# A change to a kernel

A Trainium2 kernel in Tile for eight cores. Each change is traced through the code before it is run; then its result is given, and at the end why.

## The inputs

From the reference program:

~~~python
D_MODEL = 1024
BATCH = 1
SEQ = 1024
DEPTH = 1
GRID_W = 64
CTX_LEN = 256
EPS = 1e-6
RG_WIDTH = D_MODEL
RG_BLOCKS = 16
RG_BLOCK = RG_WIDTH // RG_BLOCKS
RG_C = 8.0
CONV_W = 4
CONV_PAD_LEFT = 2
ML_WIDTH = D_MODEL
ML_HEADS = 4
ML_HEAD_DIM = ML_WIDTH // ML_HEADS
ML_QKV_BLOCK = 4
ML_CHUNK = 64
N_IN = 2 * RG_WIDTH + 2 * ML_WIDTH + 2 * D_MODEL
D_FF = int(math.ceil(8 * D_MODEL / 3 / 256)) * 256
kernel_name = "hybrid_rglru_mlstm_dit_block"
~~~

## The kernel

This version passes the check below. Parts that the changes do not touch are left out, as marked.

~~~python
from contextlib import ExitStack
import ml_dtypes
import numpy as np
import concourse.bass as bass
import concourse.tile as tile
from concourse import mybir
BF = mybir.dt.bfloat16
F32 = mybir.dt.float32
FR = mybir.dt.float32r
AF = mybir.ActivationFunctionType
ALU = mybir.AluOpType
AX = mybir.AxisListType
# ... lines 13 to 17 left out
NEG = -1.0e30
NJ = 11
D_FF = 2816
def input_shard_spec():
# ... lines 22 to 31 left out
        "ml_norm_g": (None, ALL),
        "ml_skip": (None, ALL),
# ... lines 34 to 41 stand in the diff
        f32[d, :, 0:128] = ok
        f32[d, 127 if d == 0 else 0, 128:256] = 1.0
        p = np.array([0, 1] + [2 + n for n in range(8)]) if d == 0 else np.array([1, 0] + [9 - n for n in range(8)])
        before = p[:, None] < p[None, :]
# ... lines 46 to 53 stand in the diff
    sb[:, 128:256] = 1.0
    sb[:, 256:288] = (i[:, None] // 4) == np.arange(32)[None, :]
    return f32.reshape(256, -1), b16.reshape(256, -1).astype(bf), idf, sb.astype(bf)
def kernel(tc, ins, outs):
    nc = tc.nc
    V, S, P, T, Y = nc.vector, nc.scalar, nc.gpsimd, nc.tensor, nc.sync
    pid = nc.partition_id()
    d = pid % 2
    par = (pid // 2) * 2 + (1 - d)
# ... lines 63 to 68 left out
    with es:
        ps = es.enter_context(tc.psum_pool(name="ps", bufs=8))
        K = es.enter_context(tc.sbuf_pool(name="keep", bufs=1))
        es.enter_context(tc.manual_schedule(engines={ET.PE, ET.Activation, ET.DVE, ET.Pool}))
        A = es.enter_context(tc.sbuf_pool(name="arena", bufs=1))
        def bank(dt=F32, shape=None):
            return ps.tile(shape or [128, 512], dt, name="bank", tag="bank")
        def at(kb, shape, dt, name, bufs=None):
            return A.tile(shape, dt, name=name, offset=int(kb * 1024), bufs=bufs)
        def exchange(dst, src, stream, **pat):
            with tc.collective(replica_groups=GROUP, shared_outs=[dst], sems=1, stream=stream) as cc:
                (r,) = cc.sems
                inc = cc.remote_dma_broadcast_einops(dst, src, remote_sem=r, **pat)
                cc.wait_inc(r, inc, acquire=[dst])
        hp = pid // 2
        cst = K.tile([128, 288], BF, name="cst")
        S.dma_start(out=cst[:], in_=t_cs[:, :])
        identb, onesb, bmask = cst[:, 0:128], cst[:, 128:256], cst[:, 256:288]
# ... lines 87 to 92 left out
        rgw = at(41, [128, 2, 2, 128], BF, "rgw")
        V.memset(rgw[:], 0.0)
        epsf = K.tile([128, 1], F32, name="epsf")
        V.memset(epsf[:], EPS)
        ss = K.tile([128, 3], F32, name="ss")
        V.memset(ss[:], 1.0)
        onesf = K.tile([128, 128], F32, name="onesf")
        V.memset(onesf[:], 1.0)
        S.dma_start(out=va[0:8, :], in_=ins["c"][0].rearrange("(k p) -> k p", p=128))
# ... lines 102 to 108 stand in the diff
        wmv = ins["w_mod"][0].rearrange("(k p) n -> p k n", p=128)
        Y.dma_start(out=wmA[:], in_=wmv[:, :, bass.ds(pid * 256, 256)])
        Y.dma_start(out=va[16:18, :], in_=ins["b_mod"][0, bass.ds(pid * 256, 256)].rearrange("(k p) -> k p", p=128))
        Y.dma_start(out=va[18:26, :], in_=ins["norm1_g"][0].rearrange("(k p) -> k p", p=128))
        xa = at(0, [128, 10, 1024], BF, "xa")
        win = ins["w_in"][0].rearrange("(k p) n -> p k n", p=128)
        w1 = at(28, [128, 8, 256], BF, "w1")
        identf = K.tile([128, 128], F32, name="identf")
        for s in range(10):
            if s == 2:
                Y.dma_start(out=identf[:], in_=t_ci[:, :])
            if s == 4:
                Y.dma_start(out=w1[:], in_=win[:, :, bass.ds(hp * 256 + 2048, 256)])
            Y.dma_start(out=xa[:, s, :], in_=xv[8 * s : 8 * s + 8, :, :] if s < 8 else ins["ctx"][0, 128 * (s - 8) : 128 * (s - 7), :])
        w1r = at(156.25, [128, 8, 128], BF, "w1r")
        Y.dma_start(out=w1r[:], in_=win[:, :, bass.ds(pid * 128, 128)])
        Y.dma_start(out=vb[19:21, :], in_=ins["rg_lambda"][0])
        for b in range(2):
            Y.dma_start(out=vb[4 + 4 * b : 8 + 4 * b, :], in_=ins["ml_conv_w"][0, :, bass.ds(hp * 256 + b * 128, 128)])
        Y.dma_start(out=vb[13:15, :], in_=ins["ml_conv_b"][0, bass.ds(hp * 256, 256)].rearrange("(b n) -> b n", b=2))
# ... lines 129 to 135 left out
        for q, nm in enumerate(("ml_wq", "ml_wk", "ml_wv")):
            Y.dma_start(out=w4[:, q], in_=ins[nm][0, bass.ds(hp * 64, 64)].rearrange("(b n) i o -> (n i) b o", b=2))
        wgt = K.tile([128, 2, 2, 3, 2, 4], BF, name="wgt")
        for g, nm in enumerate(("ml_wi", "ml_wf")):
            for q in range(2):
                for b in range(2):
                    Y.dma_start(
                        out=wgt[:, g, q, :, b],
                        in_=ins[nm][0, q].rearrange("(q r) h -> r q h", q=3)[bass.ds(hp * 256 + 128 * b, 128)],
                    )
        for g, nm in enumerate(("rg_wa", "rg_wx")):
            for b in range(2):
                Y.dma_start(
                    out=rgw[b * 64 : b * 64 + 64, :, g, b * 64 : b * 64 + 64],
                    in_=ins[nm][0, :, b].rearrange("d i o -> i d o"),
                )
# ... lines 152 to 160 stand in the diff
        Y.dma_start(out=va2[12:20, :], in_=ins["final_norm_g"][:].rearrange("(k p) -> k p", p=128))
        ub = at(136, [128, 2, 1288], FR, "ub")
        rb = at(188.5, [128, 1288], BF, "rb")
        z8 = K.tile([128, 8], F32, name="z8")
        P.memset(z8[:], 0.0)
        for t in (ub[:, 0], ub[:, 1], rb[:]):
            P.tensor_copy(t[:, 0:2], z8[:, 0:2])
            P.tensor_copy(t[:, 1026:1029], z8[:, 0:3])
            P.tensor_copy(t[:, 1285:1288], z8[:, 0:3])
        pv = bank(BF, [128, 128])
        T.transpose(pv[:], va[:], identb)
        junk = at(173.25, [128, 1024], BF, "junk")
        V.scalar_tensor_tensor(junk[:], x_t[:], 1.0, x_t[:], op0=ALU.mult, op1=ALU.mult, accum_out=ss[:, 0:1])
# ... lines 174 to 176 left out
        S.activation(sil[:].rearrange("p k c -> p c k"), vA[:, 0:16].rearrange("p (c k) -> p c k", c=2), AF.Silu)
        mmine = K.tile([128, 5], F32, name="mmine")
        rs = mmine[:, 4:5]
        S.activation(rs, ss[:, 0:1], AF.Sqrt, scale=1.0 / 1024, bias=epsf[:])
# ... lines 181 to 192 left out
        gat32 = at(48, [128, 8, 1280], FR, "gat32")
        gat = at(88, [128, 8, 1280], BF, "gat")
        def xtile(s):
            pt = bank(BF, [128, 8, 128])
            for k in range(8):
                T.transpose(pt[:, k, :], xa[:, s, k * 128 : k * 128 + 128], identb)
            (V.tensor_copy if s % 2 else S.copy)(gat32[:, :, 128 * s : 128 * s + 128], pt[:])
# ... lines 200 to 203 left out
        P.dma_start(out=wmB[:], in_=wmv[:, :, bass.ds(pid * 512 + 2048, 512)])
        w2 = at(108, [128, 8, 4, 128], BF, "w2")
# ... lines 206 to 212 left out
        g1n, g2n, gfn = vA[:, 18:26], vA[:, 36:44], vA[:, 44:52]
        s1 = K.tile([128, 8, 2], F32, name="s1")
        for c in range(2):
            V.scalar_tensor_tensor(s1[:, :, c], mv[:, 8:16, c], 1.0, g1n, op0=ALU.add, op1=ALU.mult)
        shb = K.tile([128, 8, 2], BF, name="shb")
        wl = at(116, [128, 8, 384], FR, "wl")
        wc = at(128, [128, 8, 256], FR, "wc")
        wcr = at(169.25, [128, 8, 128], FR, "wcr")
# ... lines 221 to 226 left out
        rsb = at(183.5, [128, 1280], F32, "rsb")
# ... lines 228 to 232 left out
        pb = bank()
# ... lines 234 to 236 left out
        bias = K.tile([128, 3, 2], F32, name="bias")
        V.tensor_copy(bias[:, 0:2], pb[:, 0:4].rearrange("p (j c) -> p j c", c=2))
        def gat_scale(eng, k):
            eng.tensor_tensor(gat[:, k, :], gat32[:, k, :], rsb[:], op=ALU.mult)
        def evac(o, hh):
            n = 256 if hh == 2 else 512
            t = at(191.25, [128, 512], F32, "ev", bufs=2)
            V.tensor_tensor(t[:, 0:n], o[:, 0:n], rsb[:, 512 * hh : 512 * hh + n], op=ALU.mult)
            return t[:, 0:n]
        def proj(b, hh):
            n = 256 if hh == 2 else 512
            o = bank()
            for k in range(8):
                w = wl[:, k, b * 128 : b * 128 + 128] if hh < 2 else wc[:, k, b * 128 : b * 128 + 128] if b < 2 else wcr[:, k, :]
                T.matmul(o[:, 0:n], w, gat32[:, k, 512 * hh : 512 * hh + n], start=(k == 0), stop=(k == 7))
            t = evac(o, hh)
            bi = bias[:, b, (1 if hh == 2 else 0) : (2 if hh == 2 else 1)]
            if hh == 2:
                dst = ub[:, b, 1029:1285] if b < 2 else rb[:, 1029:1285]
                S.activation(dst, t, AF.Identity, bias=bi)
            elif b < 2:
                S.activation(ub[:, b, 2 + 512 * hh : 2 + 512 * hh + 512], t, AF.Identity, bias=bi)
            else:
                dst = rb[:, 2:1026].rearrange("p (r c) -> p c r", c=64)[:, 32 * hh : 32 * hh + 32, :]
                S.activation(dst, t.rearrange("p (c r) -> p c r", r=16), AF.Identity, bias=bi)
        proj(0, 0)
        for s in range(6, 8):
# ... lines 264 to 324 stand in the diff
                        None,
# ... lines 326 to 355 stand in the diff
            if len(sent) > 1:
                tc.add_manual_dep(
# ... lines 358 to 360 left out
        def mat(kb, nm, name):
            t = at(kb, [128, 8, 1024], BF, name)
            for h in range(4):
# ... lines 364 to 370 stand in the diff
            for g in range(2):
                bulk(t[:, :, g, :], fsrc[:, :, g * D_FF + 256 * j : g * D_FF + 256 * j + 256])
            wfi[j] = t
        gofs = [8, 16, 24, 32, 40, 112]
        wfo = {}
        def ffn_out(j):
            n = 4 if j < 5 else 2
            t = at(gofs[j], [128, n, 1024], BF, f"wfo{j}")
            for a in range(0, n, 2):
                r0 = 512 * j + 128 * a
# ... lines 381 to 387 stand in the diff
            for j in range(4):
                T.matmul(o[:, 0:n], cdr[:, j, :] if i == 0 else cdm[:, i - 1, j, :], buf[:, base + j : base + j + n], start=(j == 0), stop=(j == 3))
# ... lines 390 to 413 stand in the diff
        gpm = K.tile([128, 8, 10, 2], F32, name="gpm")
# ... lines 415 to 430 stand in the diff
                T.matmul(pb2[:, 2 * b : 2 * b + 2], w2[:, k, b, :], shb[:, k, :], start=(k == 0), stop=(k == 7))
# ... lines 432 to 436 left out
        thr = [big[:, 0, :], big[:, 2, :]]
        thi = [big[:, 1, :], big[:, 3, :]]
# ... lines 439 to 450 stand in the diff
        xs = at(130.5, [128, 1024], BF, "xs")
        P.tensor_scalar(xs[:], xcb[:].rearrange("p b t -> p (b t)")[:, bass.ds(d * 1280 + 256, 1024)], ngh[:, 1:2], None, op0=ALU.mult)
        kw = at(178.4375, [128, 10, 256], BF, "kw")
        def do_qt(b, hh):
            o = bank()
            T.matmul(o[:], mqk[:, b, :], xc[:, b, 256 + 512 * hh : 768 + 512 * hh], start=True, stop=True)
            V.tensor_copy(qt[:, b, 512 * hh : 512 * hh + 512], o[:])
        def do_vx(cc):
# ... lines 459 to 467 stand in the diff
                c = 2 * cc + c2
# ... lines 469 to 495 stand in the diff
        fx = K.tile([128, 10], F32, name="fx")
# ... lines 497 to 504 stand in the diff
        S.activation(dum[:], epsf[:], AF.Exp)
        li = K.tile([128, 10], F32, name="li")
# ... lines 507 to 518 stand in the diff
        totb = K.tile([10, 128], F32, name="totb")
        V.tensor_copy(totb[:], o[0:10, 0:128])
        do_vx(0)
        o2 = bank()
        T.matmul(o2[:, 0:10], tri, lf[:], start=True, stop=False)
        T.matmul(o2[:, 0:10], totb[:], bef, start=False, stop=True)
        xrb = at(132.5, [128, 1280], BF, "xrb")
        for seg in (2, 0, 1):
            o, n = conv(rb[:], 0, seg)
            p0 = segpos[seg]
            S.activation(xrb[:, p0 : p0 + n], o[:, 0:n], AF.Identity, bias=rgcb)
        Bc = K.tile([128, 10], F32, name="Bc")
# ... lines 531 to 557 stand in the diff
        V.tensor_scalar(Mp[:], Mp[:], 0.0, None, op0=ALU.max)
        Mi = K.tile([128, 10], F32, name="Mi")
        V.tensor_tensor(Mi[:], Mp[:], Mend[:], op=ALU.max)
        Mt = K.tile([128, 10], F32, name="Mt")
        V.tensor_tensor(Mt[:], Mp[:], Ml[:], op=ALU.max)
        nMt = K.tile([128, 10], F32, name="nMt")
        V.tensor_scalar(nMt[:], Mt[:], -1.0, None, op0=ALU.mult)
        D = K.tile([128, 4, 10], F32, name="D")
        V.tensor_tensor(D[:, 1], Gc[:], Mi[:], op=ALU.subtract)
        V.tensor_tensor(D[:, 0], Mp[:], Mt[:], op=ALU.subtract)
# ... lines 568 to 587 stand in the diff
            for n in range(4):
                c = 2 + 4 * hh + n
                S.activation(W[:, 4 * hh + n, :], o[:, n * 128 : (n + 1) * 128], AF.Exp, bias=Gc[:, c : c + 1])
            sc = bank()
            for n in range(4):
                c = 4 * hh + n
                for b in range(2):
                    T.matmul(
                        sc[:, n * 128 : (n + 1) * 128],
                        xc[:, b, 256 + c * 128 : 256 + (c + 1) * 128],
                        qt[:, b, c * 128 : (c + 1) * 128],
# ... lines 599 to 637 stand in the diff
            Cp, Cn = Cs[(i + 1) % 2], Cs[i % 2]
            if i < 9:
                for b in range(2):
                    o = bank()
                    T.matmul(o[:, 0:257], kwf[:, bass.ds(n * 256 + b * 128, 128)], vxf[:, bass.ds(n * 257, 257)], start=True, stop=True)
                    if i == 0:
                        V.tensor_copy(Cn[:, b, :], o[:, 0:257])
                    else:
                        V.scalar_tensor_tensor(Cn[:, b, :], Cp[:, b, :], D[:, 3, bass.ds(n, 1)], o[:, 0:257], op0=ALU.mult, op1=ALU.add)
            if i >= 2:
                m = n - 2
                oi = bank()
                T.matmul(oi[:, 0:257], PTf[:, bass.ds(m * 128, 128)], vxf[:, bass.ds(n * 257, 257)], start=True, stop=False)
                for b in range(2):
                    T.matmul(oi[:, 0:257], qtb[:, b, bass.ds(m * 128, 128)], Cp[:, b, :], start=False, stop=(b == 1))
                dn = K.tile([128, 1], F32, name="dn", bufs=2)
                V.scalar_tensor_tensor(dn[:], oi[:, 256:257], -1.0, D[:, 2, bass.ds(n, 1)], op0=ALU.mult, op1=ALU.max)
                V.tensor_tensor(dn[:], dn[:], oi[:, 256:257], op=ALU.max)
                V.reciprocal(dn[:], dn[:])
# ... lines 657 to 684 stand in the diff
        V.scalar_tensor_tensor(s2[:], mvB[:, 16:24, 0], 1.0, g2n, op0=ALU.add, op1=ALU.mult)
# ... lines 686 to 696 stand in the diff
        ag = at(177.0, [128, 4, 2], F32, "ag")
# ... lines 698 to 702 left out
        S.activation(hr[:], ag[:, :, 1], AF.Sqrt, bias=epsf[:])
# ... lines 704 to 708 left out
        for h in range(2):
            o = bank(BF, [128, 4, 128])
            for m in range(4):
                mm = 4 * h + m
                T.transpose(o[:, m, :], hn[:, mm // 2, (mm % 2) * 128 : (mm % 2) * 128 + 128], identb)
            V.tensor_tensor(yml[:, 4 * h : 4 * h + 4, :], o[:], bal[:, 4 * h : 4 * h + 4, 0, :], op=ALU.mult)
            V.tensor_tensor(yml[:, 4 * h : 4 * h + 4, :], yml[:, 4 * h : 4 * h + 4, :], bal[:, 4 * h : 4 * h + 4, 1, :], op=ALU.add)
        mix = at(136.0, [128, 8, 128], BF, "mix")
        mrg = at(138.0, [128, 8, 128], F32, "mrg")
        for h in range(2):
            o = bank()
# ... lines 720 to 727 stand in the diff
            o = bank()
            for m in range(4):
                mm = 4 * h + m
# ... lines 731 to 737 stand in the diff
        x1 = at(154.25, [128, 8, 128], F32, "x1")
        sqb = at(158.25, [128, 8, 128], BF, "sqb")
        osum = bank()
        for mm in range(9):
            if mm < 8:
                h, m = divmod(mm, 4)
                if m == 0:
                    o = bank()
                for k in range(8):
                    T.matmul(o[:, m * 128 : (m + 1) * 128], wo[:, k, mm * 128 : (mm + 1) * 128], mix[:, k, :], start=(k == 0), stop=(k == 7))
                V.scalar_tensor_tensor(x1[:, mm, :], o[:, m * 128 : (m + 1) * 128], gate1h[:, mm : mm + 1], xT[:, mm, :], op0=ALU.mult, op1=ALU.add)
                S.activation(sqb[:, mm, :], x1[:, mm, :], AF.Square)
            if mm > 0:
                T.matmul(osum[:, 0:128], onesb, sqb[:, mm - 1, :], start=(mm == 1), stop=(mm == 8))
        ffn_out(3)
        ffn_out(4)
        r2 = at(176.25, [128, 128], F32, "r2")
        S.activation(r2[:], osum[:, 0:128], AF.Sqrt, scale=1.0 / 1024, bias=epsf[:])
        V.reciprocal(r2[:], r2[:])
        hT = at(160.25, [128, 8, 128], BF, "hT")
        for m in range(8):
            z = at(172.75, [128, 128], F32, "z", bufs=3)
            V.scalar_tensor_tensor(z[:], x1[:, m, :], s2[:, m : m + 1], r2[:], op0=ALU.mult, op1=ALU.mult)
            S.activation(hT[:, m, :], z[:], AF.Identity, bias=sh2[:, m : m + 1])
        S.activation(dum[:], epsf[:], AF.Silu)
        act = at(162.25, [128, 2 * NJ, 128], BF, "act")
        for j in range(NJ):
# ... lines 765 to 771 left out
            S.activation(sg[:], o[:, 0:256], AF.Silu)
            V.tensor_tensor(act[:, 2 * j : 2 * j + 2, :].rearrange("p a t -> p (a t)"), sg[:], o[:, 256:512], op=ALU.mult)
        for j in range(6):
            if j not in wfo:
                ffn_out(j)
        S.activation(dum[:], epsf[:], AF.Sqrt)
        x2 = at(168.75, [128, 8, 128], F32, "x2")
# ... lines 779 to 797 stand in the diff
        fin = at(174.25, [128, 1024], BF, "fin")
        V.tensor_scalar(fin[:, 0:512], oT[0][:].rearrange("p a t -> p (a t)"), r3[:], None, op0=ALU.mult)
        S.activation(fin[:, 512:1024], oT[1][:].rearrange("p a t -> p (a t)"), AF.Copy, scale=r3[:])
        oall = at(48, [128, 8, 1024], BF, "oall")
        exchange(oall[:], fin[:], "out", repeat="R p f -> S p R f")
# ... lines 803 to 805 left out
~~~

## The check

Each version is built for the chip and then run in the instruction-level simulator with its race detector on. The run must end, and the outputs must be finite and agree with the reference within bounds. A version can fail by a data race, a semaphore race, a deadlock, NaN or inf, wrong values, a read of memory that it has not written, or a refusal by the build. The simulator fills memory that was never written with NaN and refuses most reads of bytes that still belong to an earlier tile. Tile gives a tile its slot at its first write; tiles of one tag take their slots in the order in which the code first writes them, while other ready work may be reordered; a deadlock over slots is found when the kernel is built.

## Change 1, to the kernel above

~~~diff
--- before.py
+++ after.py
@@ -34,8 +34,8 @@
     }
 def _consts():
     bf = ml_dtypes.bfloat16
-    f32 = np.zeros((2, 128, 128 + 128 + 100 + 10), np.float32)
-    b16 = np.zeros((2, 128, 1024), np.float32)
+    f32 = np.zeros((2, 128, 128 + 128 + 100 + 10 + 2), np.float32)
+    b16 = np.zeros((2, 128, 512), np.float32)
     i = np.arange(128)
     for d in range(2):
         ok = (i[:, None] <= i[None, :]) if d == 0 else (i[:, None] >= i[None, :])
@@ -46,8 +46,8 @@
         f32[d, :, 256:356] = np.where(before.T, 0.0, NEG).reshape(1, 100)
         f32[d, :10, 356:366] = before
         mst = np.where(ok, 0.0, NEG)
-        b16[d, :, 0:512] = np.tile(mst.T, (1, 4))
-        b16[d, :, 512:1024] = np.tile(mst, (1, 4))
+        f32[d, :, 366 + (1 - d)] = NEG
+        b16[d, :, :] = np.tile(mst, (1, 4))
     idf = np.eye(128, dtype=np.float32)
     sb = np.zeros((128, 128 + 128 + 32), np.float32)
     sb[:, 0:128] = np.eye(128)
@@ -102,7 +102,7 @@
         S.dma_start(out=va[8:16, :], in_=ins["c_ctx"][:].rearrange("(k p) -> k p", p=128))
         dum = K.tile([128, 1], F32, name="dum")
         S.activation(dum[:], epsf[:], AF.Silu)
-        x_t = K.tile([128, 1024], BF, name="x_t")
+        x_t = at(175.25, [128, 1024], BF, "x_t")
         xv = ins["x"][0].rearrange("(r c) e -> c r e", c=64)
         Y.dma_start(out=x_t[:], in_=xv[bass.ds(pid * 8, 8), :, :])
         wmA = at(24, [128, 8, 256], BF, "wmA")
@@ -152,9 +152,9 @@
         gbias = K.tile([128, 2], BF, name="gbias")
         Y.dma_start(out=gbias[:, 0:1], in_=ins["ml_bi"][0, 0, :].partition_broadcast(128))
         Y.dma_start(out=gbias[:, 1:2], in_=ins["ml_bf"][0, 0, :].partition_broadcast(128))
-        dcf = at(44, [128, 366], F32, "dcf")
+        dcf = at(44, [128, 368], F32, "dcf")
         Y.dma_start(out=dcf[:], in_=t_cf[bass.ds(d * 128, 128), :])
-        dcb = at(46, [128, 1024], BF, "dcb")
+        dcb = at(46, [128, 512], BF, "dcb")
         Y.dma_start(out=dcb[:], in_=t_cb[bass.ds(d * 128, 128), :])
         Y.dma_start(out=va2[0:4, :], in_=ins["b_mod"][0, bass.ds(pid * 512 + 2048, 512)].rearrange("(k p) -> k p", p=128))
         Y.dma_start(out=va2[4:12, :], in_=ins["norm2_g"][0].rearrange("(k p) -> k p", p=128))
@@ -264,61 +264,34 @@
             xtile(s)
         proj(1, 0)
         for s in range(8, 10):
-            S.activation(junk[:], xa[:, s, :], AF.Square, accum_out=ss[:, s - 7 : s - 6])
+            xtile(s)
+        for k in range(8):
+            S.activation(wc[:, k], w1[:, k], AF.Copy, scale=s1[:, k, 1:2])
+        for s in range(8, 10):
+            V.scalar_tensor_tensor(junk[:], xa[:, s, :], 1.0, xa[:, s, :], op0=ALU.mult, op1=ALU.mult, accum_out=ss[:, s - 7 : s - 6])
         rsc = K.tile([128, 2], F32, name="rsc")
         S.activation(rsc[:], ss[:, 1:3], AF.Sqrt, scale=1.0 / 1024, bias=epsf[:])
         V.reciprocal(rsc[:], rsc[:])
-        for s in range(8, 10):
-            xtile(s)
-        o = bank()
-        for r_ in range(2):
-            T.matmul(o[:, r_ * 128 : (r_ + 1) * 128], rsc[:, r_ : r_ + 1].to_broadcast([128, 128]), identf[:], start=True, stop=True)
-        S.copy(rsb[:, 1024:1280], o[:, 0:256])
-        for k in range(8):
-            S.activation(wc[:, k], w1[:, k], AF.Copy, scale=s1[:, k, 1:2])
-        S.activation(dum[:], epsf[:], AF.Silu)
-        for k in range(5):
-            gat_scale(P, k)
         pvb = bank(BF, [128, 128])
         T.transpose(pvb[:], vb[:], identb)
         vB = K.tile([128, 128], F32, name="vB")
         V.tensor_copy(vB[:], pvb[:])
         rgcb, mlcb = vB[:, 12:13], vB[:, 13:15]
-        proj(0, 1)
-        cdr = at(36, [128, 4, 128], BF, "cdr")
-        cdm = at(32, [128, 2, 4, 128], FR, "cdm")
-        for b in range(2):
-            for j in range(4):
-                V.tensor_scalar(cdm[:, b, j, :], identb, vB[:, 4 + 4 * b + j : 5 + 4 * b + j], None, op0=ALU.mult)
-        proj(1, 1)
         bdn = at(37, [128, 3, 2, 32, 4], BF, "bdn")
         for q in range(3):
             for b in range(2):
-                V.tensor_tensor(
+                P.tensor_tensor(
                     bdn[:, q, b],
                     w4[:, q, b, :].unsqueeze(1).to_broadcast([128, 32, 4]),
                     bmask.unsqueeze(2).to_broadcast([128, 32, 4]),
                     op=ALU.mult,
                 )
         bd = [[bdn[:, q, b].rearrange("p n o -> p (n o)") for b in range(2)] for q in range(3)]
-        proj(0, 2)
-        pb = bank()
-        for k in range(8):
-            T.matmul(pb[:, 0:2], w1r[:, k, :], shb[:, k, :], start=(k == 0), stop=(k == 7))
-        V.tensor_copy(bias[:, 2], pb[:, 0:2])
-        for k in range(8):
-            V.tensor_scalar(wl[:, k, 256:384], w1r[:, k], s1[:, k, 0:1], None, op0=ALU.mult)
-        pbt = bank(BF, [128, 6, 128])
-        for q in range(3):
-            for b in range(2):
-                T.transpose(pbt[:, 2 * q + b, :], bd[q][b], identb)
-        bdt = at(38.5, [128, 6, 128], BF, "bdt")
-        V.tensor_copy(bdt[:], pbt[:])
         wgo = K.tile([128, 3, 2, 4, 2, 2], BF, name="wgo")
         for g in range(2):
             for b in range(2):
                 for q in range(3):
-                    V.tensor_scalar(
+                    P.tensor_scalar(
                         wgo[:, q, b, :, :, g],
                         wgt[:, g, :, q, b].rearrange("p d h -> p h d"),
                         1.0 / 32 if q == 1 else 0.5,
@@ -326,30 +299,55 @@
                         op0=ALU.mult,
                     )
         wgf = wgo[:].rearrange("p q b h d g -> p q b (h d g)")
+        cdr = at(36, [128, 4, 128], BF, "cdr")
+        for j in range(4):
+            P.tensor_scalar(cdr[:, j, :], identb, vB[:, j : j + 1], None, op0=ALU.mult)
+        xT = K.tile([128, 8, 128], BF, name="xT")
+        P.tensor_copy(xT[:], gat32[:, :, bass.ds(pid * 128, 128)])
+        for k in range(6):
+            gat_scale(P, k)
+        proj(0, 1)
+        cdm = at(32, [128, 2, 4, 128], FR, "cdm")
+        for b in range(2):
+            for j in range(4):
+                V.tensor_scalar(cdm[:, b, j, :], identb, vB[:, 4 + 4 * b + j : 5 + 4 * b + j], None, op0=ALU.mult)
+        o = bank()
+        for r_ in range(2):
+            T.matmul(o[:, r_ * 128 : (r_ + 1) * 128], rsc[:, r_ : r_ + 1].to_broadcast([128, 128]), identf[:], start=True, stop=True)
+        S.copy(rsb[:, 1024:1280], o[:, 0:256])
+        S.activation(dum[:], epsf[:], AF.Silu)
+        proj(0, 2)
+        pbt = bank(BF, [128, 6, 128])
+        for q in range(3):
+            for b in range(2):
+                T.transpose(pbt[:, 2 * q + b, :], bd[q][b], identb)
+        bdt = at(38.5, [128, 6, 128], BF, "bdt")
+        V.tensor_copy(bdt[:], pbt[:])
+        proj(1, 1)
+        pb = bank()
+        for k in range(8):
+            T.matmul(pb[:, 0:2], w1r[:, k, :], shb[:, k, :], start=(k == 0), stop=(k == 7))
+        V.tensor_copy(bias[:, 2], pb[:, 0:2])
+        for k in range(8):
+            V.tensor_scalar(wl[:, k, 256:384], w1r[:, k], s1[:, k, 0:1], None, op0=ALU.mult)
         proj(1, 2)
         pg = bank()
         for b in range(2):
             T.matmul(pg[:, 32 * b : 32 * b + 16], bdt[:, b, :], wgf[:, 0, b, :], start=True, stop=False)
             T.matmul(pg[:, 32 * b : 32 * b + 16], bdt[:, 2 + b, :], wgf[:, 1, b, :], start=False, stop=True)
             T.matmul(pg[:, 32 * b + 16 : 32 * b + 32], bdt[:, 4 + b, :], wgf[:, 2, b, :], start=True, stop=True)
-        gxu = K.tile([128, 64], FR, name="gxu")
+        gxu = K.tile([128, 64], BF, name="gxu")
         V.tensor_copy(gxu[:], pg[:, 0:64])
         pqk = bank()
         for b in range(2):
             T.matmul(pqk[:, b * 128 : (b + 1) * 128], bdt[:, b, :], bdt[:, 2 + b, :], start=True, stop=True)
         mqk = at(40, [128, 2, 128], FR, "mqk")
         V.tensor_scalar(mqk[:], pqk[:, 0:256].rearrange("p (b n) -> p b n", b=2), 1.0 / 16, None, op0=ALU.mult)
-        bdv = at(43, [128, 2, 128], FR, "bdv")
-        for b in range(2):
-            V.tensor_copy(bdv[:, b, :], bd[2][b])
-        for j in range(4):
-            V.tensor_scalar(cdr[:, j, :], identb, vB[:, j : j + 1], None, op0=ALU.mult)
-        gbf = K.tile([128, 2], F32, name="gbf")
-        V.tensor_copy(gbf[:], gbias[:])
-        hb = K.tile([128, 4], F32, name="hb")
-        V.tensor_scalar(hb[:], vB[:, 15:19], 0.5, None, op0=ALU.mult)
-        ngh = K.tile([128, 2], F32, name="ngh")
-        V.tensor_scalar(ngh[:], vB[:, 21:23], 0.5, None, op0=ALU.mult)
+        ubb = at(26, [128, 2, 1288], BF, "ubb")
+        V.tensor_copy(ubb[:, 0], ub[:, 0])
+        V.tensor_copy(ubb[:, 1], ub[:, 1])
+        for k in range(8):
+            V.tensor_scalar(wcr[:, k], w1r[:, k], s1[:, k, 1:2], None, op0=ALU.mult)
         sent = []
         def bulk(out, in_):
             t = Y.dma_start(out=out, in_=in_)
@@ -364,7 +362,7 @@
                 bulk(t[:, 2 * h : 2 * h + 2], ins[nm][0].rearrange("(k p) n -> p k n", p=128)[:, 2 * h : 2 * h + 2])
             return t
         fsrc = ins["w_ffn_in"][0].rearrange("(k p) n -> p k n", p=128)
-        fofs = [88, 96, 104, 48, 56, 64, 72, 80, 120, 128, 0]
+        fofs = [48, 56, 64, 72, 80, 88, 96, 104, 120, 128, 0]
         wfi = {}
         def ffn_in(j):
             t = at(fofs[j], [128, 8, 2, 256], BF, f"wfi{j}")
@@ -381,7 +379,6 @@
                 bulk(t[:, a : a + 2, :], ins["w_ffn_out"][0, r0 : r0 + 256, :].rearrange("(a p) n -> p a n", p=128))
             wfo[j] = t
         wbr = mat(0, "w_branch_rg", "wbr")
-        wbm = mat(16, "w_branch_ml", "wbm")
         def conv(buf, i, seg):
             o = bank()
             base, n = (1027, 256) if seg == 2 else (512 * seg, 512)
@@ -390,24 +387,26 @@
             return o, n
         segpos = {0: 256, 1: 768, 2: 0}
         xc = at(146.25, [128, 2, 1280], FR, "xc")
+        xcb = at(156.25, [128, 2, 1280], BF, "xcb")
         def mlconv(b):
             for seg in (2, 0, 1):
                 o, n = conv(ub[:, b], 1 + b, seg)
                 p0 = segpos[seg]
                 S.activation(xc[:, b, p0 : p0 + n], o[:, 0:n], AF.Silu, bias=mlcb[:, b : b + 1])
+        def upos(c):
+            return 1029 + 128 * c if c < 2 else 2 + 128 * (c - 2)
         def gate_half(part):
             pgt = bank()
             for c in range(10):
-                u0 = 1029 + 128 * c if c < 2 else 2 + 128 * (c - 2)
                 for b in range(2):
-                    src = xc[:, b, c * 128 : (c + 1) * 128] if part == 0 else ub[:, b, u0 : u0 + 128]
+                    src = xcb[:, b, c * 128 : (c + 1) * 128] if part == 0 else ubb[:, b, upos(c) : upos(c) + 128]
                     T.matmul(pgt[:, c * 16 : c * 16 + 16], src, gxu[:, 32 * b + 16 * part : 32 * b + 16 * part + 16], start=(b == 0), stop=(b == 1))
             return pgt[:, 0:160].rearrange("p (c s g) -> p s c g", s=8, g=2)
         mlconv(0)
         mlconv(1)
-        for k in range(8):
-            S.activation(wcr[:, k], w1r[:, k], AF.Copy, scale=s1[:, k, 1:2])
-        gat_scale(V, 6)
+        for b in range(2):
+            for p0, n in ((0, 256), (256, 512), (768, 512)):
+                V.tensor_copy(xcb[:, b, p0 : p0 + n], xc[:, b, p0 : p0 + n])
         gpu = K.tile([128, 8, 10, 2], F32, name="gpu")
         V.tensor_copy(gpu[:], gate_half(1))
         proj(2, 0)
@@ -415,16 +414,24 @@
         V.tensor_tensor(gpm[:], gate_half(0), gpu[:], op=ALU.add)
         gpa = K.tile([128, 8, 20], F32, name="gpa")
         exchange(gpa[:], gpm[:].rearrange("p s c g -> p s (c g)"), "gates", rearrange="R p S f -> S p R f")
-        xcb = at(156.25, [128, 2, 1280], BF, "xcb")
-        for b in range(2):
-            P.tensor_copy(xcb[:, b, :], xc[:, b, :])
-        gat_scale(P, 5)
+        hb = K.tile([128, 4], F32, name="hb")
+        V.tensor_scalar(hb[:], vB[:, 15:19], 0.5, None, op0=ALU.mult)
+        ngh = K.tile([128, 2], F32, name="ngh")
+        V.tensor_scalar(ngh[:], vB[:, 21:23], 0.5, None, op0=ALU.mult)
+        gbf = K.tile([128, 2], F32, name="gbf")
+        V.tensor_copy(gbf[:], gbias[:])
+        for k in (6, 7):
+            gat_scale(V, k)
+        S.activation(dum[:], epsf[:], AF.Exp)
+        kap = K.tile([128, 2], F32, name="kap")
+        S.activation(kap[:], vB[:, 19:21], AF.Exp, scale=-1.0)
         pvl = bank(BF, [128, 128])
         T.transpose(pvl[:], va2[:], identb)
         V.tensor_copy(vA[:, 32:52], pvl[:, 0:20])
         mmB = K.tile([128, 8], F32, name="mmB")
         mods(wmB, 4, mmB[:], 32)
-        w2s = w2
+        mallB = K.tile([128, 8, 8], F32, name="mallB")
+        exchange(mallB[:], mmB[:], "modsB", repeat="R p f -> S p R f")
         pb2 = bank()
         for b in range(4):
             for k in range(8):
@@ -439,12 +446,6 @@
         ta = [big[:, 4, :], big[:, 5, :]]
         aa = [big[:, 6, :], big[:, 7, :]]
         hdd = ta
-        def rg_tanh(dd):
-            for g in range(2):
-                for p0, n in ((0, 256), (256, 512), (768, 512)):
-                    o = bank()
-                    T.matmul(o[:, 0:n], rgw[:, dd, g, :], xrb[:, p0 : p0 + n], start=True, stop=True)
-                    S.activation((thr, thi)[g][dd][:, p0 : p0 + n], o[:, 0:n], AF.Tanh, scale=0.5, bias=hb[:, 2 * g + dd : 2 * g + dd + 1])
         qt = at(161.25, [128, 2, 1024], FR, "qt")
         vx = at(173.25, [128, 10, 257], BF, "vx")
         P.memset(vx[:, :, 256:257], 1.0)
@@ -459,9 +460,8 @@
             o = bank()
             for c2 in range(2):
                 c = 2 * cc + c2
-                u0 = 1029 + 128 * c if c < 2 else 2 + 128 * (c - 2)
                 for b in range(2):
-                    T.matmul(o[:, c2 * 256 + b * 128 : c2 * 256 + b * 128 + 128], ub[:, b, u0 : u0 + 128], bdv[:, b, :], start=True, stop=True)
+                    T.matmul(o[:, c2 * 256 + b * 128 : c2 * 256 + b * 128 + 128], ubb[:, b, upos(c) : upos(c) + 128], bd[2][b], start=True, stop=True)
             V.tensor_copy(vx[:, 2 * cc : 2 * cc + 2, 0:256], o[:].rearrange("p (c n) -> p c n", c=2))
             o = bank(BF, [128, 2, 2, 128])
             for c2 in range(2):
@@ -469,27 +469,50 @@
                 for b in range(2):
                     T.transpose(o[:, c2, b, :], xcb[:, b, c * 128 : (c + 1) * 128], identb)
             V.tensor_copy(kw[:, 2 * cc : 2 * cc + 2, :], o[:].rearrange("p c b n -> p c (b n)"))
+        def rg_tanh(dd):
+            for g in range(2):
+                for p0, n in ((0, 256), (256, 512), (768, 512)):
+                    o = bank()
+                    T.matmul(o[:, 0:n], rgw[:, dd, g, :], xrb[:, p0 : p0 + n], start=True, stop=True)
+                    S.activation((thr, thi)[g][dd][:, p0 : p0 + n], o[:, 0:n], AF.Tanh, scale=0.5, bias=hb[:, 2 * g + dd : 2 * g + dd + 1])
+            V.scalar_tensor_tensor(thi[dd], thi[dd], 1.0, xrb[:], op0=ALU.add, op1=ALU.mult)
+        def rg1(dd):
+            S.activation(ta[dd], thr[dd], AF.Tanh, scale=kap[:, dd : dd + 1], bias=kap[:, dd : dd + 1])
+            S.activation(aa[dd], thr[dd], AF.Exp, scale=nkap[:, dd : dd + 1], bias=nkap[:, dd : dd + 1])
+            S.activation(thr[dd], thr[dd], AF.Exp, scale=nkap2[:, dd : dd + 1], bias=nkap2[:, dd : dd + 1])
+            V.scalar_tensor_tensor(thr[dd], thr[dd], 1.0, ta[dd], op0=ALU.add, op1=ALU.mult)
+        def rg2(dd):
+            S.activation(ta[dd], thr[dd], AF.Sqrt, scale=0.25)
+            P.tensor_tensor(thi[dd], thi[dd], ta[dd], op=ALU.mult)
+        def rg3(dd):
+            hd, a_, b_ = hdd[dd], aa[dd], thi[dd]
+            if dd == 0:
+                V.tensor_tensor_scan(hd, a_, b_, 0.0, op0=ALU.mult, op1=ALU.add)
+            else:
+                V.tensor_tensor_scan(hd[:, 255::-1], a_[:, 255::-1], b_[:, 255::-1], 0.0, op0=ALU.mult, op1=ALU.add)
+                V.tensor_tensor_scan(hd[:, 1279:255:-1], a_[:, 1279:255:-1], b_[:, 1279:255:-1], hd[:, 0:1], op0=ALU.mult, op1=ALU.add)
         for b in range(2):
             for hh in range(2):
                 do_qt(b, hh)
-        proj(2, 1)
-        bun = at(136, [128, 8, 5, 128], BF, "bun")
-        SLOT = (4, 0, 2, 3)
+        bun = at(136, [128, 8, 3, 128], BF, "bun")
+        bun2 = at(142, [128, 8, 2, 128], BF, "bun2")
+        DST = ((bun, 2), (bun, 0), (bun2, 0), (bun2, 1))
+        w2s = w2
         def lat_proj(b, hh):
             o = bank()
             for k in range(8):
                 T.matmul(o[:], w2s[:, k, b, :], gat[:, k, 512 * hh : 512 * hh + 512], start=(k == 0), stop=(k == 7))
+            t, q = DST[b]
             S.activation(
-                bun[:, 4 * hh : 4 * hh + 4, SLOT[b], :],
+                t[:, 4 * hh : 4 * hh + 4, q, :],
                 o[:].rearrange("p (s t) -> p s t", s=4),
                 AF.Tanh if b else AF.Gelu_apprx_tanh,
                 scale=0.5 if b else 1.0,
                 bias=halfb[:, b : b + 1] if b else bias2[:, 0:1],
             )
-        tri, eend = dcf[:, 0:128], dcf[:, 128:256]
+        tri = dcf[:, 0:128]
         pbm = dcf[:, 256:356].rearrange("p (a b) -> p a b", a=10)
         bef = dcf[0:10, 356:366]
-        S.activation(dum[:], epsf[:], AF.Exp)
         gs = K.tile([128, 20], F32, name="gs")
         V.tensor_reduce(gs[:], gpa[:].rearrange("p r f -> p f r"), axis=AX.X, op=ALU.add)
         gv = gs[:].rearrange("p (c g) -> p c g", g=2)
@@ -497,8 +520,6 @@
         V.tensor_scalar(fx[:], gv[:, :, 1], gbf[:, 1:2], None, op0=ALU.add)
         sp = K.tile([128, 10], F32, name="sp")
         V.scalar_tensor_tensor(sp[:], fx[:], -1.0, fx[:], op0=ALU.mult, op1=ALU.max)
-        kap = K.tile([128, 2], F32, name="kap")
-        S.activation(kap[:], vB[:, 19:21], AF.Exp, scale=-1.0)
         S.activation(sp[:], sp[:], AF.Exp, scale=-1.0)
         S.activation(sp[:], sp[:], AF.Ln, bias=1.0)
         S.activation(kap[:], kap[:], AF.Ln, bias=1.0)
@@ -507,12 +528,14 @@
         V.tensor_scalar(li[:], gv[:, :, 0], gbf[:, 0:1], None, op0=ALU.add)
         for k in range(8):
             V.tensor_scalar(w2s[:, k], w2[:, k], s1[:, k, 0:1], None, op0=ALU.mult)
-        gat_scale(V, 7)
+        proj(2, 1)
         proj(2, 2)
         lf = K.tile([128, 10], F32, name="lf")
         V.scalar_tensor_tensor(lf[:], fx[:], 0.0, sp[:], op0=ALU.min, op1=ALU.subtract)
         nkap = K.tile([128, 2], F32, name="nkap")
         V.tensor_scalar(nkap[:], kap[:], -4.0, None, op0=ALU.mult)
+        nkap2 = K.tile([128, 2], F32, name="nkap2")
+        V.tensor_scalar(nkap2[:], kap[:], -8.0, None, op0=ALU.mult)
         V.tensor_scalar(kap[:], kap[:], 4.0, None, op0=ALU.mult)
         o = bank()
         T.matmul(o[0:10, 0:128], lf[:], onesf[:], start=True, stop=True)
@@ -531,27 +554,27 @@
         V.tensor_copy(Bc[:], o2[:, 0:10])
         Gc = K.tile([128, 10], F32, name="Gc")
         V.tensor_tensor(Gc[:], li[:], Bc[:], op=ALU.subtract)
+        o = bank()
+        T.transpose(o[0:10, 0:128], Gc[:], identf[:])
         do_vx(1)
-        rg_tanh(0)
+        Gr = at(191.25, [10, 3, 128], F32, "Gr")
+        zr = at(192.75, [10, 128], F32, "zr")
+        P.memset(zr[:], 0.0)
+        V.tensor_copy(Gr[:, 0, :], o[0:10, 0:128])
+        gmx = K.tile([10, 1], F32, name="gmx")
+        V.tensor_reduce(gmx[:], Gr[:, 0, :], axis=AX.X, op=ALU.max)
+        V.tensor_tensor_scan(Gr[:, 1, :], zr[:], Gr[:, 0, :], NEG, op0=ALU.add, op1=ALU.max)
+        V.tensor_tensor_scan(Gr[:, 2, ::-1], zr[:], Gr[:, 0, ::-1], NEG, op0=ALU.add, op1=ALU.max)
+        V.tensor_scalar(Gr[:, 1, :], Gr[:, 1, :], dcf[0:10, 366:367], None, op0=ALU.add)
+        V.scalar_tensor_tensor(Gr[:, 1, :], Gr[:, 2, :], dcf[0:10, 367:368], Gr[:, 1, :], op0=ALU.add, op1=ALU.max)
+        om = bank()
+        T.matmul(om[:, 16:26], gmx[:].to_broadcast([10, 128]), identf[0:10, 0:10], start=True, stop=True)
+        T.transpose(om[:, 0:10], Gr[:, 1, :], identf[0:10, 0:10])
         Ml = K.tile([128, 10], F32, name="Ml")
-        for g0, g1 in ((0, 4), (4, 8), (8, 10)):
-            n = g1 - g0
-            o = bank()
-            T.matmul(o[:, 0 : n * 128], identb, dcb[:, 0 : n * 128], start=True, stop=False)
-            for c in range(g0, g1):
-                T.matmul(
-                    o[:, (c - g0) * 128 : (c - g0 + 1) * 128], Gc[:, c : c + 1].to_broadcast([128, 128]), identf[:], start=False, stop=(c == g1 - 1)
-                )
-            V.tensor_reduce(Ml[:, g0:g1], o[:, 0 : n * 128].rearrange("p (c s) -> p c s", s=128), axis=AX.X, op=ALU.max)
-        do_vx(2)
-        rg_tanh(1)
-        o = bank()
-        T.matmul(o[:, 0:10], eend, Ml[:], start=True, stop=True)
-        do_vx(3)
-        do_vx(4)
         Mend = K.tile([128, 10], F32, name="Mend")
-        V.tensor_copy(Mend[:], o[:, 0:10])
-        mx = K.tile([128, 10, 10], F32, name="mx")
+        V.tensor_copy(Mend[:], om[:, 16:26])
+        V.tensor_copy(Ml[:], om[:, 0:10])
+        mx = at(193.25, [128, 10, 10], F32, "mx")
         V.tensor_tensor(mx[:], pbm, Mend[:].unsqueeze(1).to_broadcast([128, 10, 10]), op=ALU.add)
         Mp = K.tile([128, 10], F32, name="Mp")
         V.tensor_reduce(Mp[:], mx[:], axis=AX.X, op=ALU.max)
@@ -568,20 +591,15 @@
         V.tensor_tensor(D[:, 2], nMt[:], Bc[:], op=ALU.subtract)
         V.tensor_tensor(D[:, 3], Mp[:], Mi[:], op=ALU.subtract)
         S.activation(D[:], D[:], AF.Exp)
-        def rg1(dd):
-            S.activation(ta[dd], thr[dd], AF.Tanh, scale=kap[:, dd : dd + 1], bias=kap[:, dd : dd + 1])
-            S.activation(aa[dd], thr[dd], AF.Exp, scale=nkap[:, dd : dd + 1], bias=nkap[:, dd : dd + 1])
-            P.tensor_tensor(thr[dd], aa[dd], aa[dd], op=ALU.mult)
-        rg1(0)
-        lat_proj(1, 0)
-        for c in (0, 1, 2, 9, 3, 8, 4, 7, 5, 6):
-            V.tensor_scalar(kw[:, c, :], kw[:, c, :], D[:, 1, c : c + 1], None, op0=ALU.mult)
+        rg_tanh(0)
+        for cc in (2, 3, 4):
+            do_vx(cc)
         qtb = at(169.25, [128, 2, 1024], BF, "qtb")
         W = at(124, [128, 8, 128], BF, "W")
         PT = W
-        for hh in range(2):
-            o = bank()
-            T.matmul(o[:], identb, dcb[:, 512:1024], start=True, stop=False)
+        def weights_half(hh):
+            o = bank()
+            T.matmul(o[:], identb, dcb[:], start=True, stop=False)
             for n in range(4):
                 c = 2 + 4 * hh + n
                 T.matmul(o[:, n * 128 : (n + 1) * 128], nMt[:, c : c + 1].to_broadcast([128, 128]), identf[:], start=False, stop=(n == 3))
@@ -599,39 +617,32 @@
                         start=(b == 0),
                         stop=(b == 1),
                     )
-            V.tensor_tensor(PT[:, 4 * hh : 4 * hh + 4, :].rearrange("p n t -> p (n t)"), sc[:], W[:, 4 * hh : 4 * hh + 4, :].rearrange("p n t -> p (n t)"), op=ALU.mult)
             o = bank()
             for n in range(4):
                 T.matmul(o[:, n * 128 : (n + 1) * 128], D[:, 0, 2 + 4 * hh + n : 3 + 4 * hh + n].to_broadcast([128, 128]), identf[:], start=True, stop=True)
             for b in range(2):
                 V.tensor_tensor(qtb[:, b, 512 * hh : 512 * hh + 512], qt[:, b, 512 * hh : 512 * hh + 512], o[:], op=ALU.mult)
+            V.tensor_tensor(PT[:, 4 * hh : 4 * hh + 4, :].rearrange("p n t -> p (n t)"), sc[:], W[:, 4 * hh : 4 * hh + 4, :].rearrange("p n t -> p (n t)"), op=ALU.mult)
+        for c in (0, 1, 2, 9, 3, 8, 4, 7, 5, 6):
+            V.tensor_scalar(kw[:, c, :], kw[:, c, :], D[:, 1, c : c + 1], None, op0=ALU.mult)
+        weights_half(0)
+        rg_tanh(1)
+        weights_half(1)
+        rg1(0)
         rg1(1)
-        lat_proj(1, 1)
-        for dd in range(2):
-            V.scalar_tensor_tensor(thi[dd], thi[dd], 1.0, xrb[:], op0=ALU.add, op1=ALU.mult)
+        lat_proj(1, 0)
         hO = at(120, [128, 8 * 256], BF, "hO")
         Cs = [at(126 + 1.0625 * i, [128, 2, 257], BF, f"C{i}") for i in range(2)]
         kwf = kw[:].rearrange("p c n -> p (c n)")
         vxf = vx[:].rearrange("p c n -> p (c n)")
         PTf = PT[:].rearrange("p c n -> p (c n)")
-        def rg2(dd):
-            V.scalar_tensor_tensor(thr[dd], thr[dd], 1.0, ta[dd], op0=ALU.add, op1=ALU.mult)
-            S.activation(ta[dd], thr[dd], AF.Sqrt, scale=0.25)
-            P.tensor_tensor(thi[dd], thi[dd], ta[dd], op=ALU.mult)
-        def rg3(dd):
-            hd, a_, b_ = hdd[dd], aa[dd], thi[dd]
-            if dd == 0:
-                V.tensor_tensor_scan(hd, a_, b_, 0.0, op0=ALU.mult, op1=ALU.add)
-            else:
-                V.tensor_tensor_scan(hd[:, 255::-1], a_[:, 255::-1], b_[:, 255::-1], 0.0, op0=ALU.mult, op1=ALU.add)
-                V.tensor_tensor_scan(hd[:, 1279:255:-1], a_[:, 1279:255:-1], b_[:, 1279:255:-1], hd[:, 0:1], op0=ALU.mult, op1=ALU.add)
         extra = {
-            0: lambda: (lat_proj(2, 0), rg2(0)),
-            1: lambda: lat_proj(2, 1),
-            2: lambda: (lat_proj(3, 0), rg2(1)),
-            3: lambda: lat_proj(3, 1),
-            5: lambda: (lat_proj(0, 0), rg3(0)),
-            7: lambda: (lat_proj(0, 1), rg3(1)),
+            1: lambda: lat_proj(1, 1),
+            2: lambda: rg2(0),
+            3: lambda: lat_proj(0, 0),
+            5: lambda: (lat_proj(0, 1), rg3(0)),
+            6: lambda: rg2(1),
+            8: lambda: rg3(1),
         }
         for i in range(10):
             n = i + d * (1 - 2 * i) if i < 2 else i + d * (11 - 2 * i)
@@ -657,28 +668,31 @@
                 S.activation(hO[:, bass.ds(m * 256, 256)], oi[:, 0:256], AF.Copy, scale=dn[:])
             if i in extra:
                 extra[i]()
-        for j in range(3):
-            ffn_in(j)
-        ffn_out(5)
+        wbm = mat(16, "w_branch_ml", "wbm")
         wo = mat(32, "w_out", "wo")
-        mallB = K.tile([128, 8, 8], F32, name="mallB")
-        exchange(mallB[:], mmB[:], "modsB", repeat="R p f -> S p R f")
-        H = at(116, [128, 8, 256], BF, "H")
-        exchange(H[:], hO[:].rearrange("p (s f) -> p s f", s=8), "h", rearrange="R p S f -> S p R f")
-        V.tensor_tensor(hdd[0][:, 256:1280], hdd[0][:, 256:1280], hdd[1][:, 256:1280], op=ALU.add)
-        V.tensor_tensor(
-            bun[:, :, 4, :].rearrange("p s (c r) -> p s c r", r=16),
-            hdd[0][:, 256:1280].rearrange("p (r s c) -> p s c r", s=8, c=8),
-            bun[:, :, 4, :].rearrange("p s (c r) -> p s c r", r=16),
-            op=ALU.mult,
-        )
         V.scalar_tensor_tensor(
             bun[:, :, 1, :], bun[:, :, 0, :], 1.0, xs[:].rearrange("p (s t) -> p s t", s=8), op0=ALU.add, op1=ALU.mult
         )
         V.tensor_scalar(bun[:, :, 0, :], bun[:, :, 0, :], 1.0, ngh[:, 0:1], op0=ALU.add, op1=ALU.mult)
-        bal = at(183.5, [128, 8, 5, 128], BF, "bal")
+        V.tensor_tensor(hdd[0][:, 256:1280], hdd[0][:, 256:1280], hdd[1][:, 256:1280], op=ALU.add)
+        V.tensor_tensor(
+            bun[:, :, 2, :].rearrange("p s (c r) -> p s c r", r=16),
+            hdd[0][:, 256:1280].rearrange("p (r s c) -> p s c r", s=8, c=8),
+            bun[:, :, 2, :].rearrange("p s (c r) -> p s c r", r=16),
+            op=ALU.mult,
+        )
+        H = at(116, [128, 8, 256], BF, "H")
+        exchange(H[:], hO[:].rearrange("p (s f) -> p s f", s=8), "h", rearrange="R p S f -> S p R f")
+        bal = at(183.5, [128, 8, 3, 128], BF, "bal")
         exchange(bal[:].rearrange("p r a t -> p r (a t)"), bun[:].rearrange("p s a t -> p s (a t)"), "bundle", rearrange="R p S f -> S p R f")
-        for j in range(3, 10):
+        for g in range(2):
+            for hh in range(2):
+                lat_proj(2 + g, hh)
+        bal2 = at(189.5, [128, 8, 2, 128], BF, "bal2")
+        exchange(bal2[:].rearrange("p r a t -> p r (a t)"), bun2[:].rearrange("p s a t -> p s (a t)"), "bundle2", rearrange="R p S f -> S p R f")
+        for j in range(8):
+            ffn_in(j)
+        for j in range(8, 10):
             ffn_in(j)
         mvB = mallB[:].rearrange("p r (i c) -> p (r i) c", c=2)
         s2 = K.tile([128, 8], F32, name="s2")
@@ -686,11 +700,6 @@
         gate1h = K.tile([128, 8], F32, name="gate1h")
         V.tensor_scalar(gate1h[:], mvB[:, 0:8, 0], 0.5, None, op0=ALU.mult)
         sh2, gate2 = mvB[:, 8:16, 0], mvB[:, 24:32, 0]
-        px = bank(BF, [128, 8, 128])
-        xT = at(181.5, [128, 8, 128], BF, "xT")
-        for k in range(8):
-            T.transpose(px[:, k, :], x_t[:, k * 128 : (k + 1) * 128], identb)
-        V.tensor_copy(xT[:], px[:])
         hsum = at(146.25, [128, 4, 2, 128], F32, "hsum")
         V.tensor_tensor(hsum[:].rearrange("p h a n -> p h (a n)"), H[:, 0::2, :], H[:, 1::2, :], op=ALU.add)
         st = at(176.75, [128, 4, 6], F32, "st")
@@ -720,8 +729,8 @@
             for m in range(4):
                 mm = 4 * h + m
                 for k in range(8):
-                    T.matmul(o[:, m * 128 : (m + 1) * 128], wbr[:, k, mm * 128 : (mm + 1) * 128], bal[:, k, 4, :], start=(k == 0), stop=(k == 7))
-            V.scalar_tensor_tensor(mrg[:, 4 * h : 4 * h + 4, :], bal[:, 4 * h : 4 * h + 4, 2, :], 1.0, o[:].rearrange("p (m t) -> p m t", m=4), op0=ALU.add, op1=ALU.mult)
+                    T.matmul(o[:, m * 128 : (m + 1) * 128], wbr[:, k, mm * 128 : (mm + 1) * 128], bal[:, k, 2, :], start=(k == 0), stop=(k == 7))
+            V.scalar_tensor_tensor(mrg[:, 4 * h : 4 * h + 4, :], bal2[:, 4 * h : 4 * h + 4, 0, :], 1.0, o[:].rearrange("p (m t) -> p m t", m=4), op0=ALU.add, op1=ALU.mult)
         ffn_in(10)
         ffn_out(0)
         for h in range(2):
@@ -731,7 +740,7 @@
                 for k in range(8):
                     T.matmul(o[:, m * 128 : (m + 1) * 128], wbm[:, k, mm * 128 : (mm + 1) * 128], yml[:, k, :], start=(k == 0), stop=(k == 7))
             mml = at(142.0, [128, 4, 128], F32, "mml", bufs=2)
-            V.scalar_tensor_tensor(mml[:], bal[:, 4 * h : 4 * h + 4, 3, :], 1.0, o[:].rearrange("p (m t) -> p m t", m=4), op0=ALU.add, op1=ALU.mult)
+            V.scalar_tensor_tensor(mml[:], bal2[:, 4 * h : 4 * h + 4, 1, :], 1.0, o[:].rearrange("p (m t) -> p m t", m=4), op0=ALU.add, op1=ALU.mult)
             V.tensor_tensor(mix[:, 4 * h : 4 * h + 4, :], mml[:], mrg[:, 4 * h : 4 * h + 4, :], op=ALU.add)
         ffn_out(1)
         ffn_out(2)
@@ -779,19 +788,22 @@
         osum2 = bank()
         oT = [bank(F32, [128, 4, 128]) for _ in range(2)]
         xg = at(64, [128, 8, 128], F32, "xg")
-        for mm in range(9):
-            if mm < 8:
+        o2 = [bank(), bank()]
+        for j in range(6):
+            for mm in range(8):
                 h, m = divmod(mm, 4)
-                if m == 0:
-                    o = bank()
-                for j in range(2 * NJ):
-                    T.matmul(o[:, m * 128 : (m + 1) * 128], wfo[j // 4][:, j % 4, mm * 128 : (mm + 1) * 128], act[:, j, :], start=(j == 0), stop=(j == 2 * NJ - 1))
-                V.scalar_tensor_tensor(x2[:, mm, :], o[:, m * 128 : (m + 1) * 128], gate2[:, mm : mm + 1], x1[:, mm, :], op0=ALU.mult, op1=ALU.add)
-                S.activation(sqb[:, mm, :], x2[:, mm, :], AF.Square)
-                V.tensor_scalar(xg[:, mm, :], x2[:, mm, :], gfn[:, mm : mm + 1], None, op0=ALU.mult)
-            if mm > 0:
-                T.matmul(osum2[:, 0:1], sqb[:, mm - 1, :], onesb[:, 0:1], start=(mm == 1), stop=(mm == 8))
-                T.transpose(oT[(mm - 1) // 4][:, (mm - 1) % 4, :], xg[:, mm - 1, :], identf[:])
+                for a in range(4 if j < 5 else 2):
+                    jj = 4 * j + a
+                    T.matmul(
+                        o2[h][:, m * 128 : (m + 1) * 128], wfo[j][:, a, mm * 128 : (mm + 1) * 128], act[:, jj, :], start=(jj == 0 and m == 0), stop=(jj == 2 * NJ - 1)
+                    )
+                if j == 5:
+                    V.scalar_tensor_tensor(x2[:, mm, :], o2[h][:, m * 128 : (m + 1) * 128], gate2[:, mm : mm + 1], x1[:, mm, :], op0=ALU.mult, op1=ALU.add)
+                    S.activation(sqb[:, mm, :], x2[:, mm, :], AF.Square)
+                    V.tensor_scalar(xg[:, mm, :], x2[:, mm, :], gfn[:, mm : mm + 1], None, op0=ALU.mult)
+        for mm in range(8):
+            T.matmul(osum2[:, 0:1], sqb[:, mm, :], onesb[:, 0:1], start=(mm == 0), stop=(mm == 7))
+            T.transpose(oT[mm // 4][:, mm % 4, :], xg[:, mm, :], identf[:])
         r3 = at(177.5, [128, 1], F32, "r3")
         S.activation(r3[:], osum2[:, 0:1], AF.Sqrt, scale=1.0 / 1024, bias=epsf[:])
         V.reciprocal(r3[:], r3[:])
~~~

### Trace

1. The hunks in diff order.
- `_consts`: f32 gains columns 366 and 367, b16 shrinks to 512 columns.
- `x_t` moves from `keep` to the arena at 175.25. `dcf` becomes 368 wide, `dcb` 512 wide.
- The block after `proj(1, 0)` is reordered. `bdn`, `wgo`, `cdr` and `xT` go to Pool, with `gat_scale(P, k)` for k 0..5. The copy into `rsb[:, 1024:1280]` moves down. `gxu` becomes BF, `bdv` goes, `ubb` appears at 26, and `wcr` is scaled on V.
- `fofs` is permuted and `wbm` moves late. `xcb` is filled by V before the gates.
- The remaining `gat_scale` calls, `hb`, `ngh`, `gbf`, `kap` and the modsB exchange move. `rg_tanh`, `rg1`, `rg2` and `rg3` regroup, and `nkap2` is new.
- `bun` splits into `bun` and `bun2`, `bal` into `bal` and `bal2`.
- `Ml` comes from scans in `Gr` at 191.25, with `zr`, `gmx`, `mx` and `om`. `weights_half` replaces a loop, and `extra` changes.
- The tail multiplies with j outermost into two banks, `o2`.

2. Constants. `f32[d, :, 366 + (1 - d)] = NEG` gives d=0: column 366 is 0 and 367 is NEG; d=1 the reverse. The width 128+128+100+10+2 = 368 matches `dcf`. `dcb` holds `np.tile(mst, (1, 4))`, which was the old upper half that `weights_half` needs. How `t_cf` is declared is left out.

3. `x_t` at 175.25 takes 2 KiB, to 177.25. `junk` ends at 175.25. `vx` (173.25 + 5.02 KiB) comes later, after the only printed reader, `V.scalar_tensor_tensor(junk[:], x_t[:]...`. The old transposes of `x_t` are gone; `xT` is now `gat32[:, :, bass.ds(pid * 128, 128)]`. Tile s of `gat32` comes from `xv[8s:8s+8]`, and `x_t` was `xv[pid*8 ...]`, so the values are the same. `gat32` is never scaled in place in printed lines.

4. Is the operand of the moved `gat_scale` complete? The function, which no hunk alters, is `eng.tensor_tensor(gat[:, k, :], gat32[:, k, :], rsb[:], op=ALU.mult)`. `rsb` is `[128, 1280]`, so k = 0 reads columns 0..1279, as do k = 3 and k = 5. The printed writer of columns 1024..1279 is `S.copy(rsb[:, 1024:1280], o[:, 0:256])`.
Before the change that copy stood ahead of `for k in range(5): gat_scale(P, k)`. Now the order is: `xT` copy, `for k in range(6): gat_scale(P, k)`, `proj(0, 1)`, the `cdm` loop, the `rsc` broadcast matmuls, and then the `S.copy`. Tile derives dependencies from the access order in the code. A read traced ahead of the write becomes a write-after-read edge: the copy waits for the six multiplies, rather than they for it.

5. Could an earlier line fill those 256 columns? Lines 228 to 232 after `rsb = at(183.5, ...)` are left out. Their content cannot be read. The printed code, however, computes `rsc` for context tiles 8 and 9 only in this block, from `ss[:, 1:3]`, and its result is what the copy puts there. `evac` for hh 0 and 1 uses columns 0..1023, so apart from the six `gat_scale` calls nothing printed needs the last 256 before `proj(0, 2)`. On the printed lines, bytes 187.5 to 188.5 KiB have no writer under the name `rsb` at the first `gat_scale`.

6. Does it matter that `lat_proj` reads `gat` only at `512 * hh : 512 * hh + 512`, at most column 1023? The bad products land in `gat[:, k, 1024:1280]`, which no printed line consumes, so the outputs might stay right. The read itself still happens, on six Pool instructions. The bytes are either NaN fill or an earlier tile's, and the check treats both as a failing read.

7. Other moved reads. `vB` is written before `cdr`. `bdn` precedes `pbt`. `proj(0, 2)` follows the `rsb` copy. `wcr` is now scaled before `xcb` (156.25..161.25) takes over `w1r` (156.25..158.25), and the `pb` and `wl` reads of `w1r` also come earlier. `ubb` at 26..31.03 replaces `wmA` and `w1`, whose readers (`wc` scaling) stand earlier; `wbm` at 16 follows the loop, after `do_vx(4)`.

8. Pool operands. `bdn`, `wgo`, `cdr` and `xT` read and write SBUF only, so the rule that GpSimd has no PSUM access, stated on the Trainium skill's PSUM page, is kept.

9. Scans. For d=0, `Gr[:,1]` is a prefix maximum, and `Gr[:,2]` is a suffix maximum lowered by NEG, matching the old mask `mst.T` (s <= t). d=1 mirrors it. `gmx` broadcast against `identf[0:10, 0:10]` gives the chunk maximum in all 128 rows, which is what `eend` selected. In `om`, the matmul is finished before the transpose clears bits, so its data stand. `Gr` 191.25..192.75, `zr` ..193.25 and `mx` ..193.64 lie over `ev`, last used in `proj(2, 2)`.

10. RG path: `nkap2 = -8 kap` gives exp twice the exponent, equal to the old square. `thi` is multiplied by `xrb` once, now in `rg_tanh`. `nkap` exists before `rg1` is called.

11. Bundles: b=0 goes to slot 2, b=1 to slot 0, b=2 and 3 to `bun2` 0 and 1. The readers `bal[:, k, 2, :]`, `bal2 0` and `bal2 1` agree. `bun` 136..142 and `bun2` 142..146 replace `ub`, whose last reads are the convolutions and the `ubb` copies.

12. Tail: `start=(jj == 0 and m == 0)` clears each bank once. m = 1, 2, 3 then overwrite on clear bits and accumulate afterwards, the idiom the Trainium skill's PSUM page lists for groups on disjoint columns. `osum2`, two `oT` and two `o2` need five of eight banks.

13. Weighing: the reordered schedule and the scans close. Step 4 does not: six multiplies read the last 256 columns of `rsb` ahead of their only printed writer, on every schedule, since the dependency runs the wrong way. The expected failure is a read of unwritten or foreign bytes; NaN in `gat` would be its consequence. The remaining doubt is the omitted lines 228 to 232.

Verdict before the run: it reads memory that it has not written, or goes out of bounds (chance of passing: 8 in 100).

### Result

The version read memory that it had not written, or went out of bounds.

~~~text
concourse.bass_interp.WorkerFailure: Worker process crashed during simulation: 1 (exit code 1), 2 (exit code 1), 3 (exit code 1), 4 (exit code 1), 5 (exit code 1), 6 (exit code 1), 7 (exit code 1), 8 (exit code 1)
Worker 1 raised RuntimeError: Attempt to read data for sbuf tensor rsb_327 (id: 44) accessed memory that's partially uninitialized
(The other workers' errors are in this exception's `raised`, and on stderr.)
~~~

## Why change 1 failed

Another version passed the same check. Against the failing version:

~~~diff
--- before.py
+++ after.py
@@ -304,8 +304,6 @@
             P.tensor_scalar(cdr[:, j, :], identb, vB[:, j : j + 1], None, op0=ALU.mult)
         xT = K.tile([128, 8, 128], BF, name="xT")
         P.tensor_copy(xT[:], gat32[:, :, bass.ds(pid * 128, 128)])
-        for k in range(6):
-            gat_scale(P, k)
         proj(0, 1)
         cdm = at(32, [128, 2, 4, 128], FR, "cdm")
         for b in range(2):
@@ -315,6 +313,8 @@
         for r_ in range(2):
             T.matmul(o[:, r_ * 128 : (r_ + 1) * 128], rsc[:, r_ : r_ + 1].to_broadcast([128, 128]), identf[:], start=True, stop=True)
         S.copy(rsb[:, 1024:1280], o[:, 0:256])
+        for k in range(6):
+            gat_scale(P, k)
         S.activation(dum[:], epsf[:], AF.Silu)
         proj(0, 2)
         pbt = bank(BF, [128, 6, 128])
@@ -789,18 +789,23 @@
         oT = [bank(F32, [128, 4, 128]) for _ in range(2)]
         xg = at(64, [128, 8, 128], F32, "xg")
         o2 = [bank(), bank()]
+        zb = at(174.25, [128, 512], BF, "zb")
+        P.memset(zb[:], 0.0)
+        for h in range(2):
+            T.matmul(o2[h][:], identb, zb[:], start=True, stop=False)
         for j in range(6):
             for mm in range(8):
                 h, m = divmod(mm, 4)
                 for a in range(4 if j < 5 else 2):
                     jj = 4 * j + a
                     T.matmul(
-                        o2[h][:, m * 128 : (m + 1) * 128], wfo[j][:, a, mm * 128 : (mm + 1) * 128], act[:, jj, :], start=(jj == 0 and m == 0), stop=(jj == 2 * NJ - 1)
+                        o2[h][:, m * 128 : (m + 1) * 128], wfo[j][:, a, mm * 128 : (mm + 1) * 128], act[:, jj, :], start=False, stop=(jj == 2 * NJ - 1 and m == 3)
                     )
-                if j == 5:
-                    V.scalar_tensor_tensor(x2[:, mm, :], o2[h][:, m * 128 : (m + 1) * 128], gate2[:, mm : mm + 1], x1[:, mm, :], op0=ALU.mult, op1=ALU.add)
-                    S.activation(sqb[:, mm, :], x2[:, mm, :], AF.Square)
-                    V.tensor_scalar(xg[:, mm, :], x2[:, mm, :], gfn[:, mm : mm + 1], None, op0=ALU.mult)
+                if j == 5 and m == 3:
+                    for mq in range(4 * h, 4 * h + 4):
+                        V.scalar_tensor_tensor(x2[:, mq, :], o2[h][:, (mq % 4) * 128 : (mq % 4 + 1) * 128], gate2[:, mq : mq + 1], x1[:, mq, :], op0=ALU.mult, op1=ALU.add)
+                        S.activation(sqb[:, mq, :], x2[:, mq, :], AF.Square)
+                        V.tensor_scalar(xg[:, mq, :], x2[:, mq, :], gfn[:, mq : mq + 1], None, op0=ALU.mult)
         for mm in range(8):
             T.matmul(osum2[:, 0:1], sqb[:, mm, :], onesb[:, 0:1], start=(mm == 0), stop=(mm == 7))
             T.transpose(oT[mm // 4][:, mm % 4, :], xg[:, mm, :], identf[:])
~~~

The change moves the six Pool multiplies ahead of the line that fills the last part of their operand. `gat_scale` is `eng.tensor_tensor(gat[:, k, :], gat32[:, k, :], rsb[:], op=ALU.mult)`, so each call reads all 1280 columns of `rsb`. In the failing version `for k in range(6): gat_scale(P, k)` stands before `proj(0, 1)`, and `S.copy(rsb[:, 1024:1280], o[:, 0:256])` comes after it. Tile takes dependencies from the traced order, so the copy is ordered behind the reads, not before them. Columns 1024 to 1279 were unwritten at the first read: the message names `rsb` as "partially uninitialized". The deciding rule, that unwritten memory may as a rule not be read, comes from the check and the message.

In the starting kernel the copy stood before `for k in range(5): gat_scale(P, k)`. The repair puts the loop after the copy again, which cures the fault. Its other part, the zero matmul into `o2`, does not bear on this message.

On a chip (not run) the stray products would fall in `gat[:, k, 1024:1280]`. The only printed reader of `gat`, `lat_proj`, stops at column 1023, so by the printed lines only the checker objects.

The trace in hindsight. The forecast was right, by the right cause. Step 4 decided it: the multiplies read all of `rsb` before the copy. The result settles the doubt in step 5: the left-out lines 228 to 232 do not fill those columns.

Step 9's "last used in `proj(2, 2)`" holds: `proj(2, 1)` and `proj(2, 2)` precede `Gr` in the code, and its address sum is right too.

Step 3's "never scaled in place in printed lines" and step 5 rested partly on left-out lines. Step 12's shared-bank argument was not tested by this run, which stopped earlier.

To carry over. When a change moves a multiply earlier, compare the full column range of each operand with every partial write to it, including columns whose results nobody uses, and check that the last partial write still comes first.
